# A change to a kernel

A Trainium2 kernel in raw Bass. Each change is traced through the code before it is run; then its result is given, and at the end why.

## The inputs

From the reference program:

~~~python
D_MODEL = 1024
BATCH = 1
SEQ = 1024
DEPTH = 1
CHUNK = 128
A_GROUPS = 4
A_WIDTH = 512
A_GROUP_DIM = A_WIDTH // A_GROUPS
N_HEADS = 8
N_KV_HEADS = 2
HEAD_DIM = 64
Q_DIM = N_HEADS * HEAD_DIM
KV_DIM = N_KV_HEADS * HEAD_DIM
WINDOW = 128
BLOCK = 128
N_BUCKETS = 32
MAX_DISTANCE = 128
D_FF = 2816
CONV_WIDTH = 3
EPS = 1e-6
NEG_INF = -1e30
IN_SIZES = (A_WIDTH, A_WIDTH, Q_DIM, KV_DIM, KV_DIM, D_MODEL, D_MODEL)
IN_DIM = sum(IN_SIZES)
kernel_name = "hybrid_gated_gmlp_swa_convffn"
_drawn_inputs = setup_inputs
def setup_inputs(seed: int = 0) -> dict:
    key = jax.random.key(seed)
    ks = jax.random.split(key, 20)
    f32 = jnp.float32
    nrm = lambda k, shape, s: (jax.random.normal(k, shape, f32) * s)
    L = DEPTH
    return {
        "x": nrm(ks[0], (BATCH, SEQ, D_MODEL), 1.0),
        "g_mix": 1.0 + nrm(ks[1], (L, D_MODEL), 0.05),
        "w_in": nrm(ks[2], (L, D_MODEL, IN_DIM), D_MODEL ** -0.5),
        "g_sgu": 1.0 + nrm(ks[3], (L, A_WIDTH), 0.05),
        "w_s": nrm(ks[4], (L, A_GROUPS, CHUNK, CHUNK), CHUNK ** -0.5),
        "b_s": 1.0 + nrm(ks[5], (L, A_GROUPS, CHUNK), 0.1),
        "sinks": nrm(ks[6], (L, N_HEADS), 0.5),
        "rel_bias": nrm(ks[7], (N_BUCKETS, N_HEADS), 0.5),
        "w_pa": nrm(ks[8], (L, A_WIDTH, D_MODEL), A_WIDTH ** -0.5),
        "w_pb": nrm(ks[9], (L, Q_DIM, D_MODEL), Q_DIM ** -0.5),
        "w_out": nrm(ks[10], (L, D_MODEL, D_MODEL), D_MODEL ** -0.5),
        "g_ffn": 1.0 + nrm(ks[11], (L, D_MODEL), 0.05),
        "w_up": nrm(ks[12], (L, D_MODEL, 2 * D_FF), D_MODEL ** -0.5),
        "w_conv": nrm(ks[13], (L, CONV_WIDTH, 2 * D_FF), CONV_WIDTH ** -0.5),
        "b_conv": nrm(ks[14], (L, 2 * D_FF), 0.01),
        "w_down": nrm(ks[15], (L, D_FF, D_MODEL), D_FF ** -0.5),
        "g_final": 1.0 + nrm(ks[16], (D_MODEL,), 0.05),
    }
def setup_inputs(seed=0):
    import zlib
    import numpy as np
    out = dict(_drawn_inputs(seed))
    spreads = {}
    factors = {'g_sgu': 4.707, 'sinks': 8.0, 'b_conv': 8.0}
    for name, (base, spread) in spreads.items():
        noise = np.random.default_rng([zlib.crc32(name.encode()), seed]).standard_normal(out[name].shape)
        drawn = base * np.exp(spread * noise) if base else spread * noise
        out[name] = __import__('jax').numpy.asarray(drawn.astype(out[name].dtype))
    for name, factor in factors.items():
        out[name] = (out[name] * factor).astype(out[name].dtype)
    return out
~~~

## The kernel

This version passes the check below. Parts that the changes do not touch are left out, as marked.

~~~python
from contextlib import ExitStack
import concourse.bass as bass
from concourse import mybir
F32 = mybir.dt.float32
F32R = mybir.dt.float32r
ACT = mybir.ActivationFunctionType
ALU = mybir.AluOpType
AX_X = mybir.AxisListType.X
P = 128
SEQ = 1024
D = 1024
AW = 512
NH = 8
# ... lines 14 to 17 left out
NBUCKET = 32
# ... lines 19 to 21 left out
NB = SEQ // P
KD = D // P
KA = AW // P
HALF = 512
NF = DFF // P
NPAIR = NF // 2
SCALE = HD ** -0.5
RC = 3 * P - 1
M_IN = 0
N_IN = 14
M_A = M_IN + N_IN
M_B = M_A + 2 * KD
M_O = M_B + 2 * KD
# ... lines 35 to 41 stand in the diff
                 g_ffn, w_up, conv, w_down, g_final, out):
    ctx = ExitStack()
    with ctx:
        def sem(name):
            return ctx.enter_context(nc.semaphore(name))
        def pair(name):
            return [sem(f"{name}0"), sem(f"{name}1")]
        BASE = 16512
        KB = 1024
        def at(name, offset, shape, dt=F32):
            return nc.alloc_sbuf_tensor_at(name, shape, dt, offset=BASE + offset)
        h_hi = at("h_hi", 0, [P, KD, SEQ], F32R)
        h_lo = at("h_lo", 32 * KB, [P, KD, SEQ], F32R)
        wo_hi = at("wo_hi", 0, [P, KD, D], F32R)
        wo_lo = at("wo_lo", 32 * KB, [P, KD, D], F32R)
        f_hi = at("f_hi", 0, [P, 2, SEQ], F32R)
        f_lo = at("f_lo", 8 * KB, [P, 2, SEQ], F32R)
        wd_hi = at("wd_hi", 16 * KB, [P, 2, D], F32R)
        wd_lo = at("wd_lo", 24 * KB, [P, 2, D], F32R)
        gfin = at("gfin", 32 * KB, [P, D])
        outbuf = at("outbuf", 36 * KB, [P, 2, D])
        fl_hi = at("fl_hi", 44 * KB, [P, 2, SEQ], F32R)
        fl_lo = at("fl_lo", 52 * KB, [P, 2, SEQ], F32R)
        y_hi = at("y_hi", 64 * KB, [P, KA, SEQ], F32R)
        y_lo = at("y_lo", 80 * KB, [P, KA, SEQ], F32R)
        resid = at("resid", 64 * KB, [P, NB, D])
        gl = at("gl", 80 * KB, [P, 2 * KA, SEQ])
        u_t = gl[:, KA:2 * KA, :]
        vn = at("vn", 112 * KB, [P, NB, AW])
        half_m = at("half_m", 96 * KB, [P, KD, SEQ])
        a_hi = at("a_hi", 96 * KB, [P, KD, SEQ], F32R)
# ... lines 73 to 79 stand in the diff
        q_st = at("q_st", 156 * KB, [P, G, P])
        k_st = at("k_st", 158 * KB, [P, 2, P])
        v_st = at("v_st", 159 * KB, [P, 2, P])
        raw = at("raw", 160 * KB, [P, 2, D])
# ... lines 84 to 90 stand in the diff
        sc = at("sc", 192 * KB, [P, G, 2 * P])
        mrg = at("mrg", 192 * KB, [P, SEQ])
        sgu_t = at("sgu_t", 192 * KB, [P, 2, AW])
        gs_bc = at("gs_bc", 196 * KB, [P, AW])
        bs_bc = at("bs_bc", 198 * KB, [P, AW])
        p_t = at("p_t", 196 * KB, [P, 2, AW])
        eb = at("eb", 200 * KB, [P, SEQ])
        c_g = [at("c_g0", 192 * KB, [P, SEQ]), at("c_g1", 196 * KB, [P, SEQ])]
        c_v = [at("c_v0", 200 * KB, [P, SEQ]), at("c_v1", 188 * KB, [P, SEQ])]
        SM = 204 * KB
        wsT = at("wsT", SM, [P, KA, P])
        ident = at("ident", SM + 2048, [P, P])
        ss = at("ss", SM + 2560, [P, NB])
        ms = at("ms", SM + 2592, [P, NB])
        rs = at("rs", SM + 2624, [P, NB])
        mhalf = at("mhalf", SM + 2656, [P, NB])
        sink = at("sink", SM + 2688, [P, NH])
        nsink = at("nsink", SM + 2720, [P, NH])
# ... lines 109 to 115 left out
        rb = at("rb", 64 * KB, [P, NH])
        brow = at("brow", 65 * KB, [P, RC + 1])
        rrow = at("rrow", 67 * KB, [P, RC + 1])
        ps = ctx.enter_context(nc.psum_tensor("ps", [P, 2, 2, HALF], F32))
        aux = ctx.enter_context(nc.psum_tensor("aux", [P, 4, HALF], F32))
        s_raw = pair("raw_loaded")
        s_wx = sem("w_out_extra_loaded")
        s_hi = sem("weight_hi_made")
# ... lines 124 to 130 stand in the diff
        s_gf = sem("g_ffn_loaded")
        s_gfin = sem("g_final_loaded")
        s_conv = sem("conv_loaded")
        s_const = sem("constants_made")
        s_rrow = sem("bias_rows_ready")
        s_band = sem("band_loaded")
        s_bout = sem("bias_rows_stored")
        s_bm = sem("bias_rows_multiplied")
        s_rb = sem("bias_table_loaded")
        s_sq = sem("squares_summed")
        s_ms = sem("mean_square_ready")
        s_rs = sem("rsqrt_ready")
        s_xn = sem("block_normed")
        s_tr = sem("block_transposed")
        s_thi = sem("block_hi_made")
        s_tlo = sem("block_lo_made")
        s_vt = sem("gmlp_v_transposed")
        s_vn = sem("gmlp_v_copied")
        s_vq = sem("gmlp_v_squared")
        s_vh = sem("gmlp_v_normed")
        s_at = sem("attn_v_transposed")
        s_av = sem("attn_v_copied")
        s_sg = sem("sgu_multiplied")
        s_sb = sem("sgu_biased")
        s_yf = sem("y_a_made")
        s_yhi = sem("y_hi_made")
        s_ylo = sem("y_lo_made")
# ... lines 158 to 169 left out
        s_v = sem("values_multiplied")
# ... lines 171 to 176 left out
        s_res = sem("residual_added")
# ... lines 178 to 188 left out
        PITCH = NH * (RC + 1)
        scratch = nc.dram_tensor("band_rows", (P, NH, RC + 1), F32, kind="Internal").ap()
        band_src = bass.AP(scratch.tensor, P - 1, [[PITCH - 1, P], [RC + 1, NH], [1, 2 * P]])
        def bcast(v, n):
            return bass.AP(v.tensor, v.offset, [[0, P], [1, n]])
        def ge(eng, s, n):
            if not (isinstance(n, int) and n <= 0):
                eng.wait_ge(s, n)
        ctx.enter_context(nc.allow_non_contiguous_dma("band and broadcast loads"))
        block = ctx.enter_context(nc.Block())
        @block.sync
        def _(sp):
# ... lines 201 to 217 stand in the diff
            sp.dma_start(bs_bc[:, :], bcast(b_s, AW)).then_inc(s_gs, 16)
            sp.wait_ge(s_rrow, 1)
            sp.dma_start(scratch.rearrange("i h c -> h i c"),
                         rrow[0:NH, :].rearrange("h (o c) -> h o c", o=1).to_broadcast([NH, P, RC + 1])
                         ).then_inc(s_bout, 16)
# ... lines 223 to 225 left out
            with sp.Fori(1, N_IN // 2) as t:
                for slot in range(2):
                    load(2 * t + slot, slot, w_in[2 * t + slot])
            with sp.Fori(0, KD) as d:
                load(M_A + 2 * d, 0, w_in[N_IN + d])
                load(M_A + 2 * d + 1, 1, w_pa[d], KA * P)
            with sp.Fori(0, KD) as d:
                load(M_B + 2 * d, 0, w_in[N_IN + KD + d])
                load(M_B + 2 * d + 1, 1, w_pb[d], KA * P)
# ... lines 235 to 242 stand in the diff
            sp.wait_ge(s_mm, M_O)
            for n in range(2):
                sp.dma_start(resid[:, n, :], x[n]).then_inc(s_rx[n], 16)
            sp.wait_ge(s_mlo, KD)
            sp.dma_start(g_bc[:, :], bcast(g_ffn, D)).then_inc(s_gf, 16)
            with sp.Fori(1, NB // 2) as t:
                for slot in range(2):
                    sp.wait_ge(s_res, 2 * t + slot - 1)
                    sp.dma_start(resid[:, 2 * t + slot, :], x[2 * t + slot]).then_inc(s_rx[slot], 16)
            load(R_F, 0, w_up[0])
            load(R_F + 1, 1, w_up[NF])
            sp.wait_ge(s_tr, 2 * NB)
            sp.dma_start(conv_w[:, :, :], conv).then_inc(s_conv, 16)
            sp.wait_ge(s_mm, M_F)
            sp.dma_start(gfin[:, :], bcast(g_final, D)).then_inc(s_gfin, 16)
# ... lines 258 to 277 left out
        def _(pool):
            pool.memset(ident[:, :], 0.0).then_inc(s_const, 1)
            pool.memset(mhalf[:, :], -0.5).then_inc(s_const, 1)
            pool.wait_ge(s_const, 2)
            pool.memset(rb[NBUCKET:NBUCKET + 1, :], 1.0).then_inc(s_const, 1)
            pool.wait_ge(s_const, 3)
            pool.affine_select(out=ident[:, :], in_=ident[:, :], compare_op=ALU.not_equal, fill=1.0, base=0,
                               pattern=[[-1, P]], channel_multiplier=1).then_inc(s_const, 1)
# ... lines 286 to 294 stand in the diff
            pool.memset(v_st[:, 0, :], 0.0).then_inc(s_const, 1)
            rsqrt(NB + 1, 0, NB)
            with pool.Fori(0, NB // 2) as t:
                for j in range(2):
                    rsqrt(2 * t + (NB + 2 + j), j, j + 1)
            with pool.Fori(0, NB // 2) as t:
                for j in range(2):
                    rsqrt(2 * t + (2 * NB + 2 + j), j, j + 1)
        @block.scalar
        def _(act):
            def split_hi(dst, raw_slot, cols, landed):
                act.wait_ge(s_raw[raw_slot], 16 * landed)
                act.activation(dst, raw[:, raw_slot, 0:cols], ACT.Copy).then_inc(s_hi, 1)
            def tile_hi(t, slot, k=KD, landed=None):
                ge(act, s_mm, 2 * t + (slot - 1))
                split_hi(w_hi[:, slot, 0:k, :].rearrange("p k n -> p (k n)"), slot, k * P,
                         t + 1 if landed is None else landed)
# ... lines 312 to 322 stand in the diff
                act.activation(h_hi[:, :, n * P:(n + 1) * P],
                               aux[:, j:j + 2, :].rearrange("p b (k n) -> p (b k) n", n=P),
                               ACT.Copy).then_inc(s_thi, 1)
            in_square(0)
            in_square(1)
            for n in range(NB):
                if n + 2 < NB:
                    in_square(n + 2)
                if n in (2, 3):
                    tile_hi(0, n - 2)
                in_hi(n)
            with act.Fori(0, KA) as t:
                for j in range(2):
                    act.wait_ge(s_mm, 2 * t + (j + 1))
                    act.activation(gl[:, 2 * t + j, :], bank_pair(j), ACT.Gelu_apprx_tanh).then_inc(s_free[j], 1)
                    tile_hi(t + 1, j)
            for n in range(NB):
                act.wait_ge(s_vn, n + 1)
                act.wait_ge(s_sq, NB) if n == 0 else act.wait_ge(s_vq, n)
                act.activation(eb[:, 0:AW], vn[:, n, :], ACT.Square, accum_out=ss[:, n:n + 1]).then_inc(s_vq, 1)
            with act.Fori(KA + 1, N_IN // 2) as t:
                for j in range(2):
# ... lines 345 to 354 stand in the diff
                act.activation(q_st[:, :, :], q_t[:, :, bass.ds(n * P, P)], ACT.Copy).then_inc(s_st, 1)
                if first:
                    act.activation(k_st[:, 1, :], k_t[:, 0:P], ACT.Copy).then_inc(s_st, 1)
                else:
                    act.activation(k_st[:, :, :].rearrange("p b n -> p (b n)"),
                                   k_t[:, bass.ds(n * P - P, 2 * P)], ACT.Copy).then_inc(s_st, 1)
            def stage_v(n, first=False):
                ge(act, s_v, 2 * n)
                if first:
                    act.wait_ge(s_av, 1)
                    act.activation(v_st[:, 1, :], v_nat[:, 0, :], ACT.Copy).then_inc(s_vst, 1)
                else:
                    act.activation(v_st[:, :, :].rearrange("p b n -> p (b n)"),
                                   v_nat[:, bass.ds(n - 1, 2), :].rearrange("p b n -> p (b n)"),
                                   ACT.Copy).then_inc(s_vst, 1)
            def exps(j, first=False):
                act.wait_ge(s_sn, j + 1)
                cols = slice(P, 2 * P) if first else slice(0, 2 * P)
                for h in range(G):
                    act.activation(sc[:, h, cols], sc[:, h, cols], ACT.Exp, bias=nm[:, h:h + 1],
                                   accum_out=lsum[:, h:h + 1]).then_inc(s_e, 1)
                act.activation(es[:, :], sn[:, :], ACT.Exp).then_inc(s_e, 1)
            def probs_copy(j):
                act.wait_ge(s_t, j + 1)
                act.activation(p_t[:, :, :].rearrange("p b n -> p (b n)"),
                               aux[:, 2:4, :].rearrange("p b n -> p (b n)"), ACT.Copy).then_inc(s_pt, 1)
            def gate_tanh(c):
                act.wait_ge(s_free[1], c + N_IN // 2)
                act.wait_ge(s_mm, 2 * c + (M_A + 1))
                act.activation(eb[:, :], bank_pair(0), ACT.Tanh, scale=0.5).then_inc(s_free[0], 1)
            act.wait_ge(s_free[0], N_IN // 2)
            act.wait_ge(s_free[1], N_IN // 2)
# ... lines 387 to 405 left out
            act.wait_ge(s_mm, M_B)
            for c in range(KA):
                act.activation(y_hi[:, c, :], q_t[:, c, :], ACT.Copy).then_inc(s_yhi, 1)
            def merged_hi(d):
                act.wait_ge(s_mg, d + 1)
                act.activation(a_hi[:, d, :], mrg[:, :], ACT.Copy, scale=0.5).then_inc(s_mhi, 1)
            def b_step(d):
                gate_tanh(d + KD)
                tile_hi(d + (M_B // 2 + 1), 0)
                tile_hi(d + (M_B // 2 + 1), 1, KA)
                merged_hi(d)
            with act.Fori(0, KD - 1) as d:
                b_step(d)
            gate_tanh(2 * KD - 1)
# ... lines 420 to 426 stand in the diff
                ge(act, s_mm, n + (M_O - 1))
                act.activation(w_hi[:, slot, :, :], a_hi[:, :, bass.ds(n * P, P)].bitcast(F32),
                               ACT.Copy).then_inc(s_dhi, 1)
            def res_square(n, slot):
                act.wait_ge(s_res, n + 1)
                act.wait_ge(s_sq, n + NB)
                act.activation(eb[:, :], resid[:, n, :], ACT.Square, accum_out=ss[:, slot:slot + 1]).then_inc(s_sq, 1)
            def res_hi(n):
                act.wait_ge(s_tr, n + (NB + 1))
                act.activation(a_hi[:, :, bass.ds(n * P, P)],
# ... lines 437 to 446 stand in the diff
                    n = 2 * t + j
                    res_square(n, j)
                    if not (first and j == 0):
                        res_hi(n - 1)
                    if last:
                        tile_hi(R_F // 2, j, landed=(R_F - X_O) // 2 + 1)
# ... lines 453 to 455 left out
            with act.Fori(1, NB // 2 - 1) as t:
# ... lines 457 to 459 left out
            def conv_tap2(i, c):
                p = c // 2
                chunk = 2 * i + p if c % 2 == 0 else 2 * i + (NF + p)
                act.wait_ge(s_mm, 4 * i + (M_F + c + 1))
                ge(act, s_flo, 2 * i + (p - 1))
                act.activation((c_v if c % 2 else c_g)[p][:, :], bank_pair(c % 2), ACT.Identity,
                               bias=conv_w[:, chunk, 3:4], scale=conv_w[:, chunk, 2:3]).then_inc(s_c0, 1)
            def silu(i, p):
                act.wait_ge(s_free[0], 2 * i + (F_O + p + 1))
                act.activation(c_g[p][:, :], c_g[p][:, :], ACT.Silu).then_inc(s_si, 1)
            def hidden_hi(i, p, last=False):
                act.wait_ge(s_f, 2 * i + (p + 1))
                act.activation((fl_hi if last else f_hi)[:, p, :], c_g[p][:, :], ACT.Copy).then_inc(s_fhi, 1)
            def ffn_up_hi(i, j, slot):
                split_hi(w_hi[:, slot, :, :].rearrange("p k n -> p (k n)"), j % 2, D, 3 * i + (R_S + j - X_O) // 2 + 1)
            def ffn_down_hi(i, j, p, last=False):
                if last:
                    act.wait_ge(s_mm, M_F + 4 * NPAIR)
# ... lines 478 to 507 left out
            for n in range(NB):
                for q in (2 * n, 2 * n + 1):
                    act.wait_ge(s_da[q % 4], 4 * (NPAIR - 1) + q // 4 + 2)
                act.wait_ge(s_ms, 2 * NB + n)
                act.wait_ge(s_sq, 2 * NB + n)
                act.activation(c_v[0][:, :], resid[:, n, :], ACT.Square,
                               accum_out=ss[:, n % 2:n % 2 + 1]).then_inc(s_sq, 1)
        @block.vector
        def _(dve):
            def split_lo(dst, hi, src, made):
                dve.wait_ge(s_hi, made)
                dve.tensor_tensor(dst, src, hi.bitcast(F32), ALU.subtract).then_inc(s_lo, 1)
            def tile_lo(t, slot, k=KD):
                split_lo(w_lo[:, slot, 0:k, :].rearrange("p k n -> p (k n)"),
                         w_hi[:, slot, 0:k, :].rearrange("p k n -> p (k n)"),
                         raw[:, slot, 0:k * P], 2 * t + (slot + 1))
            def bank_pair(j):
                return ps[:, j, :, :].rearrange("p b n -> p (b n)")
            def mean_square(col, cols, width, s, count):
# ... lines 527 to 539 stand in the diff
                j = 2 * (n % 2)
                dve.tensor_tensor(h_lo[:, :, n * P:(n + 1) * P],
                                  aux[:, j:j + 2, :].rearrange("p b (k n) -> p (b k) n", n=P),
                                  h_hi[:, :, n * P:(n + 1) * P].bitcast(F32), ALU.subtract).then_inc(s_tlo, 1)
            mean_square(0, 1, D, s_sq, 1)
# ... lines 545 to 563 stand in the diff
            for n in range(NB):
                dve.scalar_tensor_tensor(out=vn[:, n, :], in0=vn[:, n, :], scalar=rs[:, n:n + 1],
                                         in1=gs_bc[:, :], op0=ALU.mult, op1=ALU.mult).then_inc(s_vh, 1)
# ... lines 567 to 597 stand in the diff
            def softmax(n, g, first):
                j = 2 * n + g
                lo = P if first else 0
                s4 = sc[:, :, lo:2 * P]
                dve.wait_ge(s_s, j + 1)
                dve.scalar_tensor_tensor(out=s4, in0=aux[:, 0:2, :].rearrange("p b (h k) -> p (b h) k", k=2 * P)[:, :, lo:2 * P],
                                         scalar=SCALE, in1=band[:, g * G:(g + 1) * G, lo:2 * P],
                                         op0=ALU.mult, op1=ALU.add).then_inc(s_sc, 1)
# ... lines 606 to 611 left out
                dve.tensor_tensor(sn[:, :], sink[:, g * G:(g + 1) * G], nm[:, :], ALU.add).then_inc(s_sn, 1)
            def normalise(n, g, first):
# ... lines 614 to 616 left out
                dve.tensor_tensor(den[:, :], lsum[:, :], es[:, :], ALU.add).then_inc(s_den, 1)
# ... lines 618 to 623 left out
            def y_b(n, g):
                dve.wait_ge(s_v, 2 * n + (g + 1))
                rows = slice(g * HD, (g + 1) * HD)
                dve.tensor_copy(q_t[rows, :, bass.ds(n * P, P)],
                                aux[rows, 2, :].rearrange("p (c n) -> p c n", n=P)).then_inc(s_yb, 1)
            def a_step(n, first):
# ... lines 630 to 637 left out
                dve.wait_ge(s_mm, 2 * n + (M_A + 2))
                dve.wait_ge(s_free[0], n + (N_IN // 2 + 1))
                dve.scalar_tensor_tensor(out=half_m[:, n, :], in0=eb[:, :], scalar=1.0, in1=bank_pair(1),
                                         op0=ALU.add, op1=ALU.mult).then_inc(s_free[1], 1)
                tile_lo(n + (M_A // 2 + 1), 1, KA)
            dve.wait_ge(s_band, 16)
            dve.wait_ge(s_const, 7)
# ... lines 645 to 649 left out
            for c in range(KA):
                dve.wait_ge(s_yhi, NB + c + 1)
                dve.tensor_tensor(y_lo[:, c, :], q_t[:, c, :], y_hi[:, c, :].bitcast(F32),
                                  ALU.subtract).then_inc(s_ylo, 1)
            def b_merge(d):
                dve.wait_ge(s_mm, 2 * d + (M_B + 2))
                dve.wait_ge(s_free[0], d + (M_B // 2 + 1))
                ge(dve, s_mlo, d)
                dve.scalar_tensor_tensor(out=mrg[:, :], in0=eb[:, :], scalar=1.0, in1=bank_pair(1),
                                         op0=ALU.add, op1=ALU.mult).then_inc(s_free[1], 1)
                dve.wait_ge(s_free[1], d + (M_B // 2 + 1))
                dve.tensor_tensor(mrg[:, :], mrg[:, :], half_m[:, d, :], ALU.add).then_inc(s_mg, 1)
            def merged_lo(d):
                dve.wait_ge(s_mhi, d + 1)
                dve.scalar_tensor_tensor(out=a_lo[:, d, :], in0=mrg[:, :], scalar=0.5,
                                         in1=a_hi[:, d, :].bitcast(F32),
                                         op0=ALU.mult, op1=ALU.subtract).then_inc(s_mlo, 1)
            def b_step(d):
                tile_lo(d + (M_B // 2 + 1), 0)
                b_merge(d)
                tile_lo(d + (M_B // 2 + 1), 1, KA)
                merged_lo(d)
            b_step(0)
# ... lines 673 to 679 stand in the diff
                dve.tensor_copy(w_lo[:, slot, :, :], a_lo[:, :, bass.ds(n * P, P)].bitcast(F32)).then_inc(s_dlo, 1)
            def residual(n, j):
                dve.wait_ge(s_mm, n + (M_O + 1))
                dve.wait_ge(s_rx[j], (n - j) * 8 + 16)
                dve.tensor_tensor(resid[:, n, :], bank_pair(j), resid[:, n, :], ALU.add).then_inc(s_res, 1)
                dve.wait_ge(s_res, n + 1)
            def res_norm(n, j):
                dve.wait_ge(s_rs, n + (NB + 2))
                dve.wait_ge(s_tr, n + (NB - 1))
                dve.scalar_tensor_tensor(out=xn2[:, j, :], in0=resid[:, n, :], scalar=rs[:, j:j + 1],
                                         in1=g_bc[:, :], op0=ALU.mult, op1=ALU.mult).then_inc(s_xn, 1)
            def res_lo(n):
                dve.wait_ge(s_thi, n + (NB + 1))
# ... lines 693 to 703 stand in the diff
                for j in range(2):
                    n = 2 * t + j
                    residual(n, j)
                    dve.wait_ge(s_sq, n + (NB + 1))
                    mean_square(j, 1, D, s_sq, n + (NB + 1))
                    if not (first and j == 0):
                        res_lo(n - 1)
                    if last:
                        tile_lo(R_F // 2, j)
# ... lines 713 to 716 left out
            with dve.Fori(1, NB // 2 - 1) as t:
# ... lines 718 to 720 left out
            def accumulate(i, q):
                dve.wait_ge(s_d, 2 * NB * i + (q + 1))
                r = resid[:, q // 2, (q % 2) * HALF:(q % 2 + 1) * HALF]
                dve.tensor_tensor(r, aux[:, q % 4, :], r, ALU.add).then_inc(s_da[q % 4], 1)
            def conv_taps(i, c, between=None):
                p = c // 2
                chunk = 2 * i + p if c % 2 == 0 else 2 * i + (NF + p)
                buf = (c_v if c % 2 else c_g)[p]
                dve.wait_ge(s_c0, 4 * i + (c + 1))
                dve.scalar_tensor_tensor(out=buf[:, 1:SEQ], in0=bank_pair(c % 2)[:, 0:SEQ - 1],
                                         scalar=conv_w[:, chunk, 1:2], in1=buf[:, 1:SEQ],
                                         op0=ALU.mult, op1=ALU.add).then_inc(s_c1, 1)
# ... lines 733 to 735 left out
                dve.scalar_tensor_tensor(out=buf[:, 2:SEQ], in0=bank_pair(c % 2)[:, 0:SEQ - 2],
                                         scalar=conv_w[:, chunk, 0:1], in1=buf[:, 2:SEQ],
                                         op0=ALU.mult, op1=ALU.add).then_inc(s_free[c % 2], 1)
            def hidden(i, p):
                dve.wait_ge(s_free[1], 2 * i + (F_O + p + 1))
# ... lines 741 to 813 left out
        def _(pe):
# ... lines 815 to 818 left out
            def chunk_part(slot, acts_hi, acts_lo, kn, half, ks):
                cols = slice(half * HALF, (half + 1) * HALF)
                for k in ks:
                    mm = product(ps[:, slot, half, :], w_hi[:, slot, k, :], w_lo[:, slot, k, :],
                                 acts_hi[:, k, cols], acts_lo[:, k, cols], k == 0, k == kn - 1)
                return mm
            def chunk(slot, acts_hi, acts_lo, kn=KD):
                for half in range(2):
                    mm = chunk_part(slot, acts_hi, acts_lo, kn, half, range(kn))
                mm.then_inc(s_mm, 1)
            def ready(r, slot, freed):
                pe.wait_ge(s_lo, r + 1)
                pe.wait_ge(s_free[slot], freed)
            def transposes(src, pairs):
                for k in range(KD):
# ... lines 834 to 888 stand in the diff
                ge(pe, s_sc, j)
                rows = slice(g * HD, (g + 1) * HD)
                lo = 1 if first else 0
                for h in range(G):
                    mm = pe.matmul(aux[:, h // 2, (h % 2) * 2 * P + lo * P:(h % 2 + 1) * 2 * P],
                                   q_st[rows, h, :], k_st[rows, lo:2, :].rearrange("p b n -> p (b n)"),
                                   start=True, stop=True)
                mm.then_inc(s_s, 1)
            def probs_t(n, g):
                j = 2 * n + g
                pe.wait_ge(s_p, G * j + G)
                ge(pe, s_yb, j)
                for b in range(2):
                    for h in range(G):
                        mm = pe.transpose(aux[:, 2 + b, h * P:(h + 1) * P], sc[:, h, b * P:(b + 1) * P], ident[:, :])
                mm.then_inc(s_t, 1)
            def values(n, g):
                j = 2 * n + g
                pe.wait_ge(s_vst, n + 1)
                pe.wait_ge(s_pt, j + 1)
                rows = slice(g * HD, (g + 1) * HD)
                for b in range(2):
# ... lines 911 to 922 stand in the diff
                probs_t(n, 0)
                scores(n, 1, first)
# ... lines 925 to 933 stand in the diff
            probs_t(NB - 1, 1)
            ready(M_B, 0, M_B // 2)
            chunk_part(0, h_hi, h_lo, KD, 0, range(0, 4))
            values(NB - 1, 1)
            chunk_part(0, h_hi, h_lo, KD, 0, range(4, 8))
            chunk_part(0, h_hi, h_lo, KD, 1, range(0, 8)).then_inc(s_mm, 1)
            pe.wait_ge(s_ylo, NB + KA)
            ready(M_B + 1, 1, M_B // 2)
            chunk(1, y_hi, y_lo, KA)
            with pe.Fori(1, KD) as d:
                ready(2 * d + M_B, 0, d + M_B // 2)
                chunk(0, h_hi, h_lo)
                ready(2 * d + (M_B + 1), 1, d + M_B // 2)
                chunk(1, y_hi, y_lo, KA)
            def out_part(j, k, hi, lo):
                for e in range(2):
                    cols = slice(e * HALF, (e + 1) * HALF)
                    mm = product(ps[:, j, e, :], hi, lo, wo_hi[:, k, cols], wo_lo[:, k, cols], k == 0, k == KD - 1)
                return mm
            def out_first(n):
                pe.wait_ge(s_free[n], F_O)
                for k in range(KD):
                    pe.wait_ge(s_lo, R_O + k + 1)
                    pe.wait_ge(s_mlo, KD if k == KD - 1 else KD - 1)
                    mm = out_part(n, k, a_hi[:, k, n * P:(n + 1) * P], a_lo[:, k, n * P:(n + 1) * P])
                mm.then_inc(s_mm, 1)
            def out_block(n, j):
                pe.wait_ge(s_dlo, n - 1)
                pe.wait_ge(s_res, n - 1)
                for k in range(KD):
                    mm = out_part(j, k, w_hi[:, j, k, :], w_lo[:, j, k, :])
                mm.then_inc(s_mm, 1)
            def res_transpose(n, j):
                pe.wait_ge(s_xn, n + (NB + 1))
                pe.wait_ge(s_tlo, n + NB)
# ... lines 969 to 977 left out
            def up(i, c, r):
                pe.wait_ge(s_lo, r + 1)
                pe.wait_ge(s_free[c % 2], 2 * i + (F_O + c // 2))
                chunk(c % 2, a_hi, a_lo)
            def down(i, made, fh, fl, wh, wl):
                pe.wait_ge(s_lo, made)
                pe.wait_ge(s_flo, 2 * i + 2)
                for q in range(2 * NB):
                    n, e = q // 2, q % 2
                    pe.wait_ge(s_da[q % 4], 4 * i + (q // 4 + 1))
                    for p in range(2):
                        mm = product(aux[:, q % 4, :], fh[:, p, n * P:(n + 1) * P], fl[:, p, n * P:(n + 1) * P],
                                     wh[:, p, e * HALF:(e + 1) * HALF], wl[:, p, e * HALF:(e + 1) * HALF],
                                     p == 0, p == 1)
                    mm.then_inc(s_d, 1)
            pe.wait_ge(s_lo, R_F + 1)
# ... lines 994 to 1004 stand in the diff
                up(i, 0, 6 * i + (R_S - 3))
                down(i - 1, 6 * i + (R_S - 1), f_hi, f_lo, wd_hi, wd_lo)
                up(i, 1, 6 * i + (R_S - 1))
                up(i, 2, 6 * i + R_S)
                up(i, 3, 6 * i + (R_S + 1))
            i = NPAIR - 1
            up(i, 0, 6 * i + (R_S - 3))
            up(i, 1, 6 * i + (R_S - 1))
            up(i, 2, 6 * i + R_S)
            up(i, 3, 6 * i + (R_S + 1))
            down(i - 1, 6 * i + (R_S - 1), f_hi, f_lo, wd_hi, wd_lo)
            down(i, 6 * i + (R_S + 4), fl_hi, fl_lo, wdl_hi, wdl_lo)
def kernel(x, g_mix, w_in, g_sgu, w_s, b_s, sinks, rel_bias, w_pa, w_pb, w_out, g_ffn, w_up, w_conv, b_conv,
# ... lines 1018 to 1055 left out
~~~

## The check

Each version is built for the chip and then run in the instruction-level simulator with its race detector on. The run must end, and the outputs must be finite and agree with the reference within bounds. A version can fail by a data race, a semaphore race, a deadlock, NaN or inf, wrong values, a read of memory that it has not written, or a refusal by the build. The simulator fills memory that was never written with NaN and refuses most reads of bytes that still belong to an earlier tile.

## Change 1, to the kernel above

~~~diff
--- before.py
+++ after.py
@@ -35,7 +35,7 @@
 M_F = M_O + NB
 F_O = M_O // 2
 R_O = M_O
-X_O = 2
+X_O = 4
 R_F = R_O + KD
 R_S = R_F + 2
 def hybrid_block(nc, x, g_mix, w_in, g_sgu, w_s, b_s, sinks, rel_bias, bucket_rows, w_pa, w_pb, w_out,
@@ -73,7 +73,7 @@
         a_lo = at("a_lo", 128 * KB, [P, KD, SEQ], F32R)
         wdl_hi = at("wdl_hi", 96 * KB, [P, 2, D], F32R)
         wdl_lo = at("wdl_lo", 104 * KB, [P, 2, D], F32R)
-        xin = at("xin", 128 * KB, [P, 4, D])
+        xin = at("xin", 128 * KB, [P, NB, D])
         qkv = at("qkv", 128 * KB, [P, 6, SEQ])
         v_t, k_t, q_t = qkv[:, 0, :], qkv[:, 1, :], qkv[:, 2:6, :]
         v_nat = at("v_nat", 152 * KB, [P, NB, P])
@@ -84,7 +84,7 @@
         w_hi = at("w_hi", 168 * KB, [P, 2, KD, P], F32R)
         w_lo = at("w_lo", 176 * KB, [P, 2, KD, P], F32R)
         band = at("band", 184 * KB, [P, NH, 2 * P])
-        wo_raw = at("wo_raw", 184 * KB, [P, X_O, D])
+        wo_raw = [at(f"wo_raw{i}", place * KB, [P, D])[:, :] for i, place in enumerate((184, 188, 196, 156))]
         xn2 = at("xn2", 184 * KB, [P, 2, D])
         conv_w = at("conv_w", 184 * KB, [P, 2 * NF, 4])
         g_bc = at("g_bc", 192 * KB, [P, D])
@@ -124,7 +124,7 @@
         s_lo = sem("weight_lo_made")
         s_mm = sem("chunk_multiplied")
         s_free = pair("pair_evacuated")
-        s_x = [sem(f"x_loaded{i}") for i in range(4)]
+        s_x = [sem(f"x_loaded{i}") for i in range(NB)]
         s_small = sem("smalls_loaded")
         s_gm = sem("g_mix_loaded")
         s_gs = sem("sgu_vectors_loaded")
@@ -201,17 +201,19 @@
             def load(r, slot, src, cols=D):
                 ge(sp, s_lo, r - 1)
                 sp.dma_start(raw[:, slot, 0:cols], src).then_inc(s_raw[slot], 16)
-            sp.dma_start(xin[:, 0, :], x[0]).then_inc(s_x[0], 16)
+            def load_x(n):
+                sp.dma_start(xin[:, n, :], x[n]).then_inc(s_x[n], 16)
+            load_x(0)
             sp.dma_start(g_bc[:, :], bcast(g_mix, D)).then_inc(s_gm, 16)
             for n in range(1, 4):
-                sp.dma_start(xin[:, n, :], x[n]).then_inc(s_x[n], 16)
+                load_x(n)
             load(0, 0, w_in[0])
+            load_x(4)
             load(1, 1, w_in[1])
+            for n in range(5, NB):
+                load_x(n)
             sp.dma_start(rb[0:NBUCKET, :], rel_bias).then_inc(s_rb, 16)
             sp.dma_start(brow[0:NBUCKET + 1, :], bucket_rows).then_inc(s_rb, 16)
-            for n in range(4, NB):
-                sp.wait_ge(s_xn, n - 3)
-                sp.dma_start(xin[:, n - 4, :], x[n]).then_inc(s_x[n - 4], 16)
             sp.dma_start(wsT[:, :, :], w_s).then_inc(s_small, 16)
             sp.dma_start(sink[:, :], bcast(sinks, NH)).then_inc(s_small, 16)
             sp.dma_start(gs_bc[:, :], bcast(g_sgu, AW)).then_inc(s_gs, 16)
@@ -235,8 +237,9 @@
             load(R_O, 0, w_out[0])
             load(R_O + 1, 1, w_out[1])
             sp.wait_ge(s_sc, 2 * NB)
-            for k in range(2, 2 + X_O):
-                sp.dma_start(wo_raw[:, k - 2, :], w_out[k]).then_inc(s_wx, 16)
+            sp.wait_ge(s_v, 2 * NB)
+            for k in range(X_O):
+                sp.dma_start(wo_raw[k], w_out[k + 2]).then_inc(s_wx, 16)
             for k in range(2 + X_O, KD):
                 sp.wait_ge(s_lo, R_O + (k - 1 - X_O if k < 4 + X_O else k - 1))
                 sp.dma_start(raw[:, k % 2, :], w_out[k]).then_inc(s_raw[k % 2], 16)
@@ -286,9 +289,8 @@
             def rsqrt(count, lo, hi):
                 pool.wait_ge(s_ms, count)
                 pool.tensor_tensor(rs[:, lo:hi], ms[:, lo:hi], mhalf[:, lo:hi], ALU.pow).then_inc(s_rs, 1)
-            with pool.Fori(0, NB // 4) as t:
-                for j in range(4):
-                    rsqrt(4 * t + j + 1, j, j + 1)
+            for n in range(NB):
+                rsqrt(n + 1, n, n + 1)
             pool.wait_ge(s_small, 32)
             pool.affine_select(out=wsT[:, :, :], in_=wsT[:, :, :], compare_op=ALU.is_ge, fill=0.0, base=0,
                                pattern=[[0, KA], [1, P]], channel_multiplier=-1).then_inc(s_const, 1)
@@ -312,11 +314,9 @@
             def bank_pair(j):
                 return ps[:, j, :, :].rearrange("p b n -> p (b n)")
             def in_square(n):
-                j = n % 4
-                act.wait_ge(s_x[j], 16 * (n // 4 + 1))
-                ge(act, s_ms, n - 3)
+                act.wait_ge(s_x[n], 16)
                 ge(act, s_sq, n)
-                act.activation(eb[:, :], xin[:, j, :], ACT.Square, accum_out=ss[:, j:j + 1]).then_inc(s_sq, 1)
+                act.activation(eb[:, :], xin[:, n, :], ACT.Square, accum_out=ss[:, n:n + 1]).then_inc(s_sq, 1)
             def in_hi(n):
                 act.wait_ge(s_tr, n + 1)
                 j = 2 * (n % 2)
@@ -345,10 +345,11 @@
                     tile_hi(t, j)
             act.wait_ge(s_band, 16)
             for n in range(NB):
+                if n == 4:
+                    tile_hi(N_IN // 2, 0)
                 act.wait_ge(s_yf, n + 1)
                 act.activation(y_hi[:, :, n * P:(n + 1) * P],
                                sgu_t[:, n % 2, :].rearrange("p (c n) -> p c n", n=P), ACT.Copy).then_inc(s_yhi, 1)
-            tile_hi(N_IN // 2, 0)
             tile_hi(N_IN // 2, 1, KA)
             def stage_qk(n, first=False):
                 ge(act, s_s, 2 * n)
@@ -420,7 +421,7 @@
             def w_out_hi(k):
                 if 2 <= k < 2 + X_O:
                     act.wait_ge(s_wx, 16 * X_O)
-                    act.activation(wo_hi[:, k, :], wo_raw[:, k - 2, :], ACT.Copy).then_inc(s_hi, 1)
+                    act.activation(wo_hi[:, k, :], wo_raw[k - 2], ACT.Copy).then_inc(s_hi, 1)
                 else:
                     split_hi(wo_hi[:, k, :], k % 2, D, (R_O + k - (X_O if k >= 2 else 0)) // 2 + 1)
             def block_hi(n, slot):
@@ -437,10 +438,10 @@
                                aux[:, 0:2, :].rearrange("p b (k n) -> p (b k) n", n=P),
                                ACT.Copy).then_inc(s_thi, 1)
             act.wait_ge(s_mm, M_O - 1)
-            for k in range(KD // 2):
+            for k in range(6):
                 w_out_hi(k)
             merged_hi(KD - 1)
-            for k in range(KD // 2, KD):
+            for k in range(6, KD):
                 w_out_hi(k)
             def o_step(t, first, last):
                 for j in range(2):
@@ -527,13 +528,10 @@
                 dve.wait_ge(s, count)
                 dve.tensor_scalar(ms[:, col:col + cols], ss[:, col:col + cols], 1.0 / width, EPS,
                                   ALU.mult, ALU.add).then_inc(s_ms, 1)
-            dve.wait_ge(s_bm, 1)
-            dve.tensor_copy(rrow[0:NH, 0:RC], aux[0:NH, 3, 0:RC])
-            dve.memset(rrow[0:NH, RC:RC + 1], 0.0).then_inc(s_rrow, 1)
             def in_norm(n):
                 dve.wait_ge(s_rs, n + 1)
                 ge(dve, s_tr, n - 1)
-                dve.scalar_tensor_tensor(out=xn2[:, n % 2, :], in0=xin[:, n % 4, :], scalar=rs[:, n % 4:n % 4 + 1],
+                dve.scalar_tensor_tensor(out=xn2[:, n % 2, :], in0=xin[:, n, :], scalar=rs[:, n:n + 1],
                                          in1=g_bc[:, :], op0=ALU.mult, op1=ALU.mult).then_inc(s_xn, 1)
             def in_lo(n):
                 dve.wait_ge(s_thi, n + 1)
@@ -545,19 +543,27 @@
             dve.wait_ge(s_gm, 16)
             for n in range(NB):
                 if n + 1 < NB:
-                    mean_square((n + 1) % 4, 1, D, s_sq, n + 2)
+                    mean_square(n + 1, 1, D, s_sq, n + 2)
                 in_norm(n)
                 if n in (3, 4):
                     tile_lo(0, n - 3)
                 if n >= 1:
                     in_lo(n - 1)
             in_lo(NB - 1)
-            with dve.Fori(1, KA + 1) as t:
+            dve.wait_ge(s_bm, 1)
+            dve.tensor_copy(rrow[0:NH, 0:RC], ps[0:NH, 1, 1, 0:RC])
+            dve.memset(rrow[0:NH, RC:RC + 1], 0.0).then_inc(s_rrow, 1)
+            with dve.Fori(1, KA) as t:
                 for j in range(2):
                     tile_lo(t, j)
-            for n in range(NB):
-                dve.wait_ge(s_vt, n + 1)
-                dve.tensor_copy(vn[:, n, :], aux[:, n % 4, :]).then_inc(s_vn, 1)
+            def v_out(ns):
+                for n in ns:
+                    dve.wait_ge(s_vt, n + 1)
+                    dve.tensor_copy(vn[:, n, :], aux[:, n % 4, :]).then_inc(s_vn, 1)
+            v_out(range(4))
+            for j in range(2):
+                tile_lo(KA, j)
+            v_out(range(4, NB))
             mean_square(0, NB, AW, s_vq, NB)
             dve.wait_ge(s_rs, NB + 1)
             dve.wait_ge(s_gs, 32)
@@ -567,31 +573,37 @@
             def qkv_out(t, j):
                 dve.wait_ge(s_mm, 2 * t + (j + 1))
                 dve.tensor_copy(qkv[:, 2 * t + (j - 2 * KA), :], bank_pair(j)).then_inc(s_free[j], 1)
-            with dve.Fori(KA, N_IN // 2 - 1) as t:
-                for j in range(2):
-                    qkv_out(t, j)
-                    tile_lo(t + 1, j)
+            for j in range(2):
+                qkv_out(KA, j)
+                tile_lo(KA + 1, j)
             dve.wait_ge(s_at, 1)
             dve.tensor_copy(v_nat[:, :, :].rearrange("p b n -> p (b n)"),
                             aux[:, 0:2, :].rearrange("p b n -> p (b n)")).then_inc(s_av, 1)
+            for j in range(2):
+                qkv_out(KA + 1, j)
+                tile_lo(KA + 2, j)
             def y_a_lo(n):
                 dve.wait_ge(s_yhi, n + 1)
                 dve.tensor_tensor(y_lo[:, :, n * P:(n + 1) * P],
                                   sgu_t[:, n % 2, :].rearrange("p (c n) -> p c n", n=P),
                                   y_hi[:, :, n * P:(n + 1) * P].bitcast(F32), ALU.subtract).then_inc(s_ylo, 1)
-            for n in range(NB):
+            def y_a(n):
                 dve.wait_ge(s_sg, n + 1)
                 ge(dve, s_ylo, n - 1)
-                dve.tensor_tensor(sgu_t[:, n % 2, :], aux[:, (n + 2) % 4, :], bs_bc[:, :], ALU.add).then_inc(s_sb, 1)
+                dve.tensor_tensor(sgu_t[:, n % 2, :], aux[:, n % 4, :], bs_bc[:, :], ALU.add).then_inc(s_sb, 1)
                 if n >= 1:
                     y_a_lo(n - 1)
                 t3 = sgu_t[:, n % 2, :].rearrange("p (c n) -> p c n", n=P)
                 dve.wait_ge(s_sb, n + 1)
                 dve.tensor_tensor(t3, t3, u_t[:, :, n * P:(n + 1) * P], ALU.mult).then_inc(s_yf, 1)
+            for n in range(4):
+                y_a(n)
+            qkv_out(N_IN // 2 - 1, 0)
+            tile_lo(N_IN // 2, 0)
+            for n in range(4, NB):
+                y_a(n)
             y_a_lo(NB - 1)
-            for j in range(2):
-                qkv_out(N_IN // 2 - 1, j)
-            tile_lo(N_IN // 2, 0)
+            qkv_out(N_IN // 2 - 1, 1)
             tile_lo(N_IN // 2, 1, KA)
             dve.wait_ge(s_small, 32)
             dve.tensor_scalar(nsink[:, :], sink[:, :], -1.0, None, ALU.mult).then_inc(s_const, 1)
@@ -673,7 +685,7 @@
             with dve.Fori(1, KD - 1) as d:
                 b_step(d)
             def w_out_lo(k):
-                split_lo(wo_lo[:, k, :], wo_hi[:, k, :], wo_raw[:, k - 2, :] if 2 <= k < 2 + X_O else raw[:, k % 2, :],
+                split_lo(wo_lo[:, k, :], wo_hi[:, k, :], wo_raw[k - 2] if 2 <= k < 2 + X_O else raw[:, k % 2, :],
                          R_O + k + 1)
             def block_lo(n, slot):
                 dve.wait_ge(s_dhi, n - 1)
@@ -693,11 +705,14 @@
                 dve.tensor_tensor(a_lo[:, :, bass.ds(n * P, P)],
                                   aux[:, 0:2, :].rearrange("p b (k n) -> p (b k) n", n=P),
                                   a_hi[:, :, bass.ds(n * P, P)].bitcast(F32), ALU.subtract).then_inc(s_tlo, 1)
-            for k in range(KD // 2):
+            for k in range(4):
                 w_out_lo(k)
             b_merge(KD - 1)
+            for k in range(4, 6):
+                w_out_lo(k)
+            dve.wait_ge(s_lo, R_O + 6)
             merged_lo(KD - 1)
-            for k in range(KD // 2, KD):
+            for k in range(6, KD):
                 w_out_lo(k)
             dve.wait_ge(s_gf, 16)
             def o_step(t, first, last):
@@ -834,55 +849,68 @@
                     mm = pe.transpose(aux[:, pairs + k // 4, (k % 4) * P:(k % 4 + 1) * P],
                                       src[:, k * P:(k + 1) * P], ident[:, :])
                 mm.then_inc(s_tr, 1)
-            pe.wait_ge(s_const, 4)
-            pe.wait_ge(s_rb, 32)
-            pe.matmul(aux[0:NH, 3, 0:RC], rb[0:NBUCKET + 1, :], brow[0:NBUCKET + 1, 0:RC],
-                      start=True, stop=True).then_inc(s_bm, 1)
             def in_transpose(n, j):
                 pe.wait_ge(s_xn, n + 1)
                 ge(pe, s_tlo, n - 1)
                 transposes(xn2[:, j, :], 2 * j)
-            in_transpose(0, 0)
-            pe.wait_ge(s_rrow, 1)
-            in_transpose(1, 1)
-            with pe.Fori(1, NB // 2) as t:
-                for j in range(2):
-                    in_transpose(2 * t + j, j)
+            pe.wait_ge(s_const, 4)
+            for n in range(NB // 2):
+                in_transpose(n, n % 2)
             def in_pair(t):
                 for j in range(2):
                     pe.wait_ge(s_lo, 2 * t + (j + 1))
                     ge(pe, s_free[j], t)
                     chunk(j, h_hi, h_lo)
+            pe.wait_ge(s_tlo, NB // 2)
+            for n in range(NB // 2, NB):
+                j, ks = (n - NB // 2) // 2, range(4) if n % 2 == 0 else range(4, KD)
+                pe.wait_ge(s_lo, j + 1)
+                chunk_part(j, h_hi, h_lo, KD, 0, ks)
+                in_transpose(n, n % 2)
+            pe.wait_ge(s_rb, 32)
+            pe.matmul(ps[0:NH, 1, 1, 0:RC], rb[0:NBUCKET + 1, :], brow[0:NBUCKET + 1, 0:RC],
+                      start=True, stop=True).then_inc(s_bm, 1)
             pe.wait_ge(s_tlo, NB)
-            in_pair(0)
-            with pe.Fori(1, KA) as t:
+            chunk_part(0, h_hi, h_lo, KD, 1, range(KD)).then_inc(s_mm, 1)
+            pe.wait_ge(s_rrow, 1)
+            chunk_part(1, h_hi, h_lo, KD, 1, range(KD)).then_inc(s_mm, 1)
+            def v_transposes(ns):
+                for n in ns:
+                    ge(pe, s_vn, n - 3)
+                    for c in range(KA):
+                        mm = pe.transpose(aux[:, n % 4, c * P:(c + 1) * P], gl[:, c, n * P:(n + 1) * P], ident[:, :])
+                    mm.then_inc(s_vt, 1)
+            with pe.Fori(1, KA - 1) as t:
                 in_pair(t)
             for j in range(2):
                 pe.wait_ge(s_free[j], 2)
-            for n in range(NB):
-                ge(pe, s_vn, n - 3)
-                for c in range(KA):
-                    mm = pe.transpose(aux[:, n % 4, c * P:(c + 1) * P], gl[:, c, n * P:(n + 1) * P], ident[:, :])
-                mm.then_inc(s_vt, 1)
-            with pe.Fori(KA, N_IN // 2 - 1) as t:
-                in_pair(t)
+            v_transposes(range(4))
+            in_pair(KA - 1)
+            v_transposes(range(4, NB))
+            in_pair(KA)
             pe.wait_ge(s_vn, NB)
             pe.wait_ge(s_free[0], KA + 1)
             for n in range(NB):
                 mm = pe.transpose(aux[:, n // 4, (n % 4) * P:(n % 4 + 1) * P], v_t[:, n * P:(n + 1) * P], ident[:, :])
             mm.then_inc(s_at, 1)
+            in_pair(KA + 1)
+            def spatial(ns):
+                for n in ns:
+                    pe.wait_ge(s_vh, n + 1)
+                    ge(pe, s_sb, n - 3)
+                    for g in range(KA):
+                        mm = pe.matmul(aux[:, n % 4, g * P:(g + 1) * P], vn[:, n, g * P:(g + 1) * P],
+                                       wsT[:, g, :], start=True, stop=True)
+                    mm.then_inc(s_sg, 1)
             pe.wait_ge(s_const, 5)
-            for n in range(NB):
-                pe.wait_ge(s_vh, n + 1)
-                if n == 2:
-                    pe.wait_ge(s_av, 1)
-                ge(pe, s_sb, n - 3)
-                for g in range(KA):
-                    mm = pe.matmul(aux[:, (n + 2) % 4, g * P:(g + 1) * P], vn[:, n, g * P:(g + 1) * P],
-                                   wsT[:, g, :], start=True, stop=True)
-                mm.then_inc(s_sg, 1)
-            in_pair(N_IN // 2 - 1)
-            pe.wait_ge(s_sb, NB)
+            pe.wait_ge(s_av, 1)
+            spatial(range(4))
+            for j in range(2):
+                pe.wait_ge(s_lo, N_IN - 1 + j)
+                pe.wait_ge(s_free[j], N_IN // 2 - 1)
+                chunk(j, h_hi, h_lo)
+                if j == 0:
+                    spatial(range(4, NB))
             def scores(n, g, first):
                 j = 2 * n + g
                 pe.wait_ge(s_st, 2 * n + 2)
@@ -911,12 +939,16 @@
                     mm = pe.matmul(aux[rows, 2, :], v_st[:, b, rows], p_t[:, b, :], start=b == 0, stop=b == 1)
                 mm.then_inc(s_v, 1)
             def a_step(n, first):
-                if not first:
+                if first:
+                    ready(2 * n + M_A, 0, n + M_A // 2)
+                    chunk_part(0, h_hi, h_lo, KD, 0, range(0, 4))
+                    pe.wait_ge(s_sb, NB)
+                    scores(n, 0, first)
+                else:
                     probs_t(n - 1, 1)
-                scores(n, 0, first)
-                ready(2 * n + M_A, 0, n + M_A // 2)
-                chunk_part(0, h_hi, h_lo, KD, 0, range(0, 4))
-                if not first:
+                    scores(n, 0, first)
+                    ready(2 * n + M_A, 0, n + M_A // 2)
+                    chunk_part(0, h_hi, h_lo, KD, 0, range(0, 4))
                     values(n - 1, 1)
                 chunk_part(0, h_hi, h_lo, KD, 0, range(4, 8))
                 chunk_part(0, h_hi, h_lo, KD, 1, range(0, 4))
@@ -925,9 +957,10 @@
                 chunk_part(0, h_hi, h_lo, KD, 1, range(4, 8)).then_inc(s_mm, 1)
                 values(n, 0)
                 ready(2 * n + (M_A + 1), 1, n + M_A // 2)
+                if first:
+                    pe.wait_ge(s_ylo, NB)
                 chunk(1, y_hi, y_lo, KA)
             pe.wait_ge(s_const, 6)
-            pe.wait_ge(s_ylo, NB)
             a_step(0, True)
             with pe.Fori(1, KD) as n:
                 a_step(n, False)
@@ -994,11 +1027,14 @@
             pe.wait_ge(s_res, NB - 1)
             pe.wait_ge(s_tlo, NB + NB // 2)
             chunk_part(0, a_hi, a_lo, KD, 0, range(KD))
+            pe.wait_ge(s_lo, R_F + 2)
+            pe.wait_ge(s_res, NB)
+            chunk_part(1, a_hi, a_lo, KD, 0, range(0, 4))
             res_transpose(NB - 1, 1)
+            chunk_part(1, a_hi, a_lo, KD, 0, range(4, KD))
             pe.wait_ge(s_tlo, 2 * NB)
-            chunk_part(0, a_hi, a_lo, KD, 1, range(KD)).then_inc(s_mm, 1)
-            pe.wait_ge(s_res, NB)
-            up(0, 1, R_F + 1)
+            for j in range(2):
+                chunk_part(j, a_hi, a_lo, KD, 1, range(KD)).then_inc(s_mm, 1)
             up(0, 2, R_S)
             up(0, 3, R_S + 1)
             with pe.Fori(1, NPAIR - 1) as i:
~~~

### Trace

1. The diff, hunk by hunk.
 - Constants: `X_O` goes from 2 to 4.
 - Buffers: `xin` grows from `[P, 4, D]` to `[P, NB, D]` at 128 KB. `wo_raw` becomes four 4 KB pieces at 184, 188, 196 and 156 KB. `s_x` becomes eight semaphores.
 - Sync queue: all eight x loads go out with no `s_xn` wait. The `w_out` extras gain `s_v >= 2 * NB`.
 - Pool: `rsqrt` is unrolled over eight columns.
 - Scalar: `in_square` uses column and slot n. `tile_hi(N_IN // 2, 0)` moves into the y loop. The `w_out_hi` split becomes 6/2.
 - Vector: the bias-row copy moves after `in_lo` and reads `ps[.,1,1]`. `v_out`, `qkv_out` and `y_a` are interleaved with `tile_lo`. `merged_lo(KD - 1)` gains a wait.
 - Tensor: first-pair chunk halves go between transposes. The v transposes, spatial matmuls, `a_step` and the first FFN pair are reordered.

2. Extent of the new `xin`. One row is 1024 × 4 = 4 KB, so slot n lies at 128 + 4n KB. Slots 0 to 3 lie at 128 to 144 KB, slot 4 at 144, slot 5 at 148, slot 6 at 152, slot 7 at 156 to 160 KB. The raw buffer starts at 160 KB, so it is clear. The other names in the newly covered 144 to 160 KB are the tail of `qkv` (to 152), `v_nat` (152 to 156), `q_st` (156), `k_st` (158), `v_st` (159 to 160) and `a_lo`. Which of these is written while x is still live?
 - `qkv` is written by `qkv_out`, which follows all of `in_norm` on the Vector queue and waits `s_mm >= 2 * KA + 1`; those chunks come after every transpose, hence after every `in_norm`. Closed.
 - `v_nat` is written after `s_at`, later still. Closed.
 - `q_st` and `k_st` are staged by Scalar far later, closed in the same way.
 - `v_st` has one early writer: `pool.memset(v_st[:, 0, :], 0.0).then_inc(s_const, 1)`, directly after the Pool hunk.

3. That memset, followed. `v_st` is `[P, 2, P]` of fp32: 1 KB from 159 KB. `v_st[:, 0, :]` is 159 to 159.5 KB, which is `xin[:, 7, 768:896]`. The Pool order, with the hunk printed through to the memset, is:
 - `rsqrt(n + 1, n, n + 1)` for n = 0 to 7; the last waits `s_ms >= 8`.
 - `pool.wait_ge(s_small, 32)`.
 - `affine_select` on `wsT`.
 - the memset.
 Readers of slot 7 are `in_square(7)` on Scalar and `in_norm(7)` on Vector.
 Scalar read: `in_square(7)` raises `s_sq` to 8, `mean_square(7, ...)` waits `s_sq >= 8` and raises `s_ms` to 8, and Pool waits for that. Ordered.
 DMA write of slot 7: ordered through `act.wait_ge(s_x[n], 16)` and the same chain.
 Vector read: `in_norm(7)` does `dve.wait_ge(s_rs, n + 1)`, that is 8, and then `ge(dve, s_tr, n - 1)`, that is 6, then reads `xin[:, 7, :]`. The value 8 of `s_rs` comes from Pool's last `rsqrt`, so the read comes after that instruction. It signals only `s_xn`, and Pool waits on no `s_xn`.
 Does `s_small` order it? Its increments come from the `w_s` and `sinks` loads. On the Sync queue these now follow the x, `w_in[0]`, `w_in[1]`, `rb` and `brow` loads, and `load(0, ...)` and `load(1, ...)` have `ge` arguments of −1 and 0, which emit no wait. The old `sp.wait_ge(s_xn, n - 3)` lines are removed. So `s_small` can reach 32 early and says nothing about `in_norm(7)`.
 Nothing orders the memset with the read. In the kernel before, slots ended at 144 KB and the bytes were disjoint.

4. How near are they in time? At n = 6 Vector runs `mean_square(7)`, then `in_norm(6)` (waits `s_tr >= 5`), then `in_lo(5)`, which waits `s_thi >= 6`, and then `in_norm(7)`. `s_tr` 6 and `s_thi` 6 need the transpose of block 5, which Tensor issues only after `chunk_part(0, ..., range(4, KD))`. Pool meanwhile needs one small `pow` and one `affine_select` over 512 columns. So the memset can well land before the read, zeroing 128 columns of block 7. Engines run independently and order only through semaphores, as the Trainium skill's big-picture page states, so this is an unsynchronised write and read.

5. The remaining places, briefly. `wo_raw[3]` at 156 KB overlaps `q_st`, `k_st`, `v_st`; its load waits `s_sc` and `s_v` at 16, after the last scores and values. `wo_raw[2]` at 196 KB overlaps `p_t`, which `s_v` also closes. `a_lo[:, 7, :]` lies on `wo_raw[3]`; `dve.wait_ge(s_lo, R_O + 6)` before `merged_lo(KD - 1)` closes it, since k = 5 makes R_O + 6.

6. `X_O = 4` counts: R_O = M_O = 14 + 16 + 16 = 46. For k = 0 the landed count is 24, and for k = 6 it is (46 + 6 − 4) // 2 + 1 = 25. `R_F` = 54 gives (54 − 4) // 2 + 1 = 26. Consecutive. The raw reuse waits are R_O + 1 and R_O + 2 for k = 6 and 7, right.

7. Bias rows: Tensor writes `ps[0:NH, 1, 1, ...]`, Vector copies and raises `s_rrow`, and Tensor waits `s_rrow` before `chunk_part(1, ..., 1, ...)`. The chunk between them writes `ps[0,1]`, another bank. No cycle: Tensor's wait `s_tlo >= NB` needs `in_lo(7)`, which precedes Vector's `s_bm` wait, and the matmul does not need the copy.

8. First-pair interleave: `s_tlo >= 4` needs `in_lo(3)` at Vector trip 4, behind `tile_lo(0, 1)`, fed by Scalar trip 3's `tile_hi(0, 1)`; that waits only for raw. `in_norm(4)` needs `s_tr >= 3`, already issued. No deadlock there.

9. Weighing. The overlap of `xin` slot 7 with `v_st[:, 0, :]` is fixed by offsets, and the Pool memset and the Vector read of `in_norm(7)` are unordered on every schedule, early in the kernel. Wrong values would only be its consequence if the zeros land first; the race detector should report the pair itself. Forecast: a data race on SBUF between Pool's memset and Vector's `in_norm(7)`.

Verdict before the run: it fails with a data race (chance of passing: 4 in 100).

### Result

The version failed with a data race.

~~~text
RaceCondition: Single-core race (core 0)
READ(xin_71) without proper synchronization with prior op WRITE(v_st_76) which is Pool instruction #19, but this READ is only synchronized with Pool instructions through #17.
Prior Instruction I-402 :  PL Memset out=[dt.float32@v_st_76_set:[[256, 128], [1, 128]]] mode=Const constant=0  update:S[constants_made]++1
Current Instruction I-1212 : DVE TensorScalarPtr wait:S[block_transposed]>=6 out=[dt.float32@xn2_85_set+1024:[[2048, 128], [1, 1024]]] in=[dt.float32@xin_71_set+7168:[[8192, 128], [1, 1024]], dt.float32@rs_103_set+7:[[8, 128], [1, 1]], dt.float32@g_bc_87_set:[[1024, 128], [1, 1024]]] op0=AluOpType.mult reverse0=False op1=AluOpType.mult reverse1=False apply_transpose=False is_tensor_scalar_addr=False is_scalar_tensor_tensor=True is_tensor_tensor_scan=False negate_second_output=False  update:S[block_normed]++1
~~~

## Trying a fix

Step 3 found it: Memset I-402, Pool #19, zeroes `v_st[:, 0, :]`; I-1212 is `in_norm(7)` reading `xin_71+7168`, slot 7, ordered only through #17. The enlarged `xin` exposed this. Pool must wait for eight `s_xn` before the memset; no other early writer overlaps it.

~~~diff
--- before.py
+++ after.py
@@ -295,4 +295,5 @@
             pool.affine_select(out=wsT[:, :, :], in_=wsT[:, :, :], compare_op=ALU.is_ge, fill=0.0, base=0,
                                pattern=[[0, KA], [1, P]], channel_multiplier=-1).then_inc(s_const, 1)
+            pool.wait_ge(s_xn, NB)
             pool.memset(v_st[:, 0, :], 0.0).then_inc(s_const, 1)
             rsqrt(NB + 1, 0, NB)
~~~

`s_xn` reaches 8 only when `in_norm(7)` completes, so the memset follows the read. No cycle appears: that norm needs `s_rs` 8, already given by Pool, and transposes needing only `s_const` 4. Later `s_xn` increments come from Vector after the counted ones. `s_const` 6 and `rsqrt(NB + 1, ...)` are needed only later. The remaining risk is a second fault in the wide reordering, which the early race may have hidden. Chance of passing: 85 in 100.

The patched version passed the check.

The run confirms that eight `s_xn` before the memset close the race and that no deadlock or second fault fails this check; no chip ran it. The patch cures the fault and gives up only the memset's overlap with the last norms. The forecast's "transposes needing only `s_const` 4" is false: that holds among constants, but they also wait for `s_xn` and `s_tlo`, and those of blocks 4 to 7 follow waits on `s_lo`.

## Why change 1 failed

The deciding rule is on the Trainium skill's big-picture page: engines run in parallel and synchronise only through semaphores. A count raised before the last read of a buffer therefore does not order that read before another engine's write. Before the change `xin` ended at 144 KB, so disjoint addresses protected the same memset. A chip could be harmed: zeros landing first would corrupt block 7's normalised rows (not run).

The trace in hindsight. The forecast was right. Step 3 decided it: it saw that `s_rs` at 8 reaches only to the last of the eight `rsqrt` calls, while "Pool waits on no `s_xn`". Step 2's list of the names in 144 to 160 KB leaves out `wo_raw[3]` at 156 KB, which step 5 takes up and closes. The patched version's pass bears out, for this check, what steps 5 to 8 conclude on `wo_raw`, the landed counts, the bias rows and the first-pair interleave. Step 4's timing, that the memset may land before the read, fits the message, which calls the memset the prior operation and the read the current one; no run on a chip shows it.

To carry over. When a buffer at a hand-set offset grows, list every name placed on the newly covered bytes, early constant memsets included. For each writer that must come after the buffer's reads, check that the completion of every engine's last read leads to it, directly or through a chain of waits. A semaphore raised by an instruction before that read does not order it.
